# A change to a kernel

A Trainium2 kernel in Tile. Each change is traced through the code before it is run; then its result is given, and at the end why.

## The inputs

From the reference program:

~~~python
D_MODEL = 1024
BATCH = 1
SEQ = 1024
DEPTH = 1
GRID_W = 64
CTX_LEN = 256
D_POOL = 1024
POOL_GROUPS = 4
POOL_WINDOWS = (2, 4, 8, 16)
POOL_GW = D_POOL // POOL_GROUPS
D_LRU = 1024
LRU_BLOCKS = 8
LRU_BW = D_LRU // LRU_BLOCKS
LRU_CONV_W = 4
LRU_C = 8.0
D_FF = 3 * D_MODEL
FFN_CONV_W = 3
N_MOD = 6
EPS = 1e-6
D_IN = D_POOL + 2 * D_LRU + 2 * D_MODEL
SPLITS = (D_POOL, D_POOL + D_LRU, D_POOL + 2 * D_LRU, D_POOL + 2 * D_LRU + D_MODEL)
kernel_name = 'hybrid_pool_rglru_convffn_dit_block'
_drawn_inputs = setup_inputs
def setup_inputs(seed: int = 0) -> dict:
    key = jax.random.key(seed)
    ks = jax.random.split(key, 32)
    f32 = jnp.float32
    def nrm(k, shape, scale):
        return jax.random.normal(k, shape, f32) * scale
    p_lam = jax.random.uniform(ks[19], (DEPTH, 2, D_LRU), f32, 0.9, 0.999)
    return {
        'x': nrm(ks[0], (BATCH, SEQ, D_MODEL), 1.0),
        'c': nrm(ks[1], (BATCH, D_MODEL), 1.0),
        'ctx': nrm(ks[2], (BATCH, CTX_LEN, D_MODEL), 1.0),
        'c_ctx': nrm(ks[3], (D_MODEL,), 1.0),
        'w_mod': nrm(ks[4], (DEPTH, D_MODEL, N_MOD * D_MODEL), D_MODEL ** -0.5),
        'b_mod': nrm(ks[5], (DEPTH, N_MOD * D_MODEL), 0.01),
        'g_pre_mix': 1.0 + nrm(ks[6], (DEPTH, D_MODEL), 0.05),
        'g_post_mix': 1.0 + nrm(ks[7], (DEPTH, D_MODEL), 0.05),
        'g_pre_ffn': 1.0 + nrm(ks[8], (DEPTH, D_MODEL), 0.05),
        'g_post_ffn': 1.0 + nrm(ks[9], (DEPTH, D_MODEL), 0.05),
        'w_in': nrm(ks[10], (DEPTH, D_MODEL, D_IN), D_MODEL ** -0.5),
        'pool_w': nrm(ks[11], (DEPTH, POOL_GROUPS, POOL_GW, POOL_GW), POOL_GW ** -0.5),
        'pool_scale': 1.0 + nrm(ks[12], (DEPTH, D_POOL), 0.1),
        'lru_conv_w': nrm(ks[13], (DEPTH, LRU_CONV_W, D_LRU), LRU_CONV_W ** -0.5),
        'lru_conv_b': nrm(ks[14], (DEPTH, D_LRU), 0.01),
        'lru_wa': nrm(ks[15], (DEPTH, 2, LRU_BLOCKS, LRU_BW, LRU_BW), LRU_BW ** -0.5),
        'lru_ba': nrm(ks[16], (DEPTH, 2, D_LRU), 0.01),
        'lru_wx': nrm(ks[17], (DEPTH, 2, LRU_BLOCKS, LRU_BW, LRU_BW), LRU_BW ** -0.5),
        'lru_bx': nrm(ks[18], (DEPTH, 2, D_LRU), 0.01),
        'lru_lambda': jnp.log(p_lam) - jnp.log1p(-p_lam),
        'w_proj_pool': nrm(ks[20], (DEPTH, D_POOL, D_MODEL), D_POOL ** -0.5),
        'w_proj_lru': nrm(ks[21], (DEPTH, D_LRU, D_MODEL), D_LRU ** -0.5),
        'w_out': nrm(ks[22], (DEPTH, D_MODEL, D_MODEL), D_MODEL ** -0.5),
        'w_up': nrm(ks[23], (DEPTH, D_MODEL, 2 * D_FF), D_MODEL ** -0.5),
        'ffn_conv_w': nrm(ks[24], (DEPTH, FFN_CONV_W, FFN_CONV_W, 1, D_FF), 1.0 / FFN_CONV_W),
        'ffn_conv_b': nrm(ks[25], (DEPTH, D_FF), 0.01),
        'w_down': nrm(ks[26], (DEPTH, D_FF, D_MODEL), D_FF ** -0.5),
    }
def setup_inputs(seed=0):
    import zlib
    import numpy as np
    out = dict(_drawn_inputs(seed))
    spreads = {}
    factors = {'ctx': 22.851,
     'b_mod': 3.164,
     'lru_conv_b': 6.088,
     'lru_ba': 64.0,
     'lru_bx': 39.628,
     'ffn_conv_b': 8.0}
    for name, (base, spread) in spreads.items():
        noise = np.random.default_rng([zlib.crc32(name.encode()), seed]).standard_normal(out[name].shape)
        drawn = base * np.exp(spread * noise) if base else spread * noise
        out[name] = __import__('jax').numpy.asarray(drawn.astype(out[name].dtype))
    for name, factor in factors.items():
        out[name] = (out[name] * factor).astype(out[name].dtype)
    return out
~~~

## The kernel

This version passes the check below.

~~~python
from contextlib import ExitStack
import concourse.bass as bass
import concourse.tile as tile
from concourse import mybir
from concourse.masks import make_identity
from concourse._compat import with_exitstack
F32 = mybir.dt.float32
F32R = mybir.dt.float32r
AF = mybir.ActivationFunctionType
ALU = mybir.AluOpType
PSUM = bass.MemoryType.PSUM
D = 1024
SEQ = 1024
CTX = 256
P = 128
KT = 8
ROWS = 16
COLS = 64
NF = 24
NB = 8
WINDOWS = (2, 4, 8, 16)
EPS = 1e-6
SX = SEQ + CTX
_VEC_PARTS = [
    ("b_mod", 16), ("g_pre_mix", 8), ("pool_scale", 8), ("lru_conv_w", 32), ("lru_conv_b", 8),
    ("lru_ba", 16), ("lru_bx", 16), ("lam", 16), ("ffn_conv_w", 216), ("ffn_conv_b", 24), ("cc", 16),
]
VOFF = {}
_o = 0
for _n, _w in _VEC_PARTS:
    VOFF[_n] = _o
    _o += _w
NV = _o
@with_exitstack
def block_kernel(ctx: ExitStack, tc: tile.TileContext, x, cx, vecs, rowv, icnt, w_mod, w_in, pool_w,
                 lru_w, w_pp, w_pl, w_out, w_up, w_down, out):
    nc = tc.nc
    V, A, G, T = nc.vector, nc.scalar, nc.gpsimd, nc.tensor
    cpool = ctx.enter_context(tc.tile_pool(name="cpool", bufs=1))
    gpool = ctx.enter_context(tc.tile_pool(name="gpool", bufs=1))
    small = ctx.enter_context(tc.tile_pool(name="small", bufs=1))
    H = lambda name: gpool.tile([P, 2, KT, 2, 512], F32R, name=name, tag="H")
    vec = cpool.tile([P, NV], F32, name="vec")
    nc.sync.dma_start(vec, vecs)
    def vcol(name, i, n=1):
        return vec[:, VOFF[name] + i:VOFF[name] + i + n]
    ident = cpool.tile([P, P], F32, name="ident")
    make_identity(nc, ident)
    yl_d = tc.dram_tile([KT, P, 2, SEQ], F32R, name="yl_d")
    yp_d = tc.dram_tile([KT, P, 2, SEQ], F32R, name="yp_d")
    sg_d = tc.dram_tile([KT, P, 2, SEQ], F32, name="sg_d")
    gl_d = tc.dram_tile([KT, P, SEQ], F32, name="gl_d")
    m_d = tc.dram_tile([KT, P, 2, SEQ], F32R, name="m_d")
    x1_d = tc.dram_tile([SEQ, D], F32, name="x1_d")
    ga2_d = tc.dram_tile([1, D], F32, name="ga2_d")
    nm = [0]
    def uid(s):
        nm[0] += 1
        return f"{s}{nm[0]}"
    def f32(ap):
        return ap.bitcast(F32)
    def split(hi, lo, src):
        A.copy(hi, src)
        V.tensor_sub(lo, src, f32(hi))
    def load_w(src, n=1024, tag="whl", shape=None, bufs=3, pool=None):
        raw = gpool.tile([P, n], F32, name=uid("raw"), tag="raw", bufs=3)
        nc.sync.dma_start(raw, src)
        w = (pool or gpool).tile([P, 2, n], F32R, name=uid("whl"), tag=tag, bufs=bufs)
        split(w[:, 0, :], w[:, 1, :], raw)
        return w
    def rstd_of(ss, n):
        nb = 3 if n == 1 else 1
        ms = small.tile([P, n], F32, name=uid("ms"), tag=f"ms{n}", bufs=nb)
        V.tensor_scalar(ms, ss, 1.0 / D, EPS, op0=ALU.mult, op1=ALU.add)
        y = small.tile([P, n], F32, name=uid("rs"), tag=f"rs{n}", bufs=nb)
        A.activation(y, ms, AF.Sqrt)
        V.reciprocal(y, y)
        q = small.tile([P, n], F32, name=uid("q"), tag=f"q{n}", bufs=nb)
        V.tensor_mul(q, y, y)
        V.tensor_mul(q, q, ms)
        V.tensor_scalar(q, q, -0.5, 1.5, op0=ALU.mult, op1=ALU.add)
        V.tensor_mul(y, y, q)
        return y
    cs = cpool.tile([P, KT, 2], F32, name="cs")
    ccv = vcol("cc", 0, 16).rearrange("p (k s) -> p k s", s=2)
    S1 = cpool.tile([P, KT, 2], F32, name="S1")
    B1 = cpool.tile([P, KT, 2], F32, name="B1")
    n4 = cpool.tile([P, 16], F32, name="n4")
    p4 = cpool.tile([P, 16], F32, name="p4")
    n8 = cpool.tile([P, 16], F32, name="n8")
    hba = vcol("lru_ba", 0, 32)
    def normed_rows(src, pool, tag, bufs, xT_of, psum, ptag, pbufs, n_tok):
        tiles = []
        ss = small.tile([P, n_tok], F32, name=uid("ss"), tag=f"ss{n_tok}")
        for j in range(n_tok):
            xs = pool.tile([P, D], F32, name=uid("xs"), tag=tag, bufs=bufs)
            nc.sync.dma_start(xs, src[j * P:(j + 1) * P, :])
            junk = psum.tile([P, D], F32, name=uid("jk"), tag=ptag, bufs=pbufs)
            A.activation(junk, xs, AF.Square, accum_out=ss[:, j:j + 1])
            tiles.append(xs)
        r = rstd_of(ss, n_tok)
        for j, xs in enumerate(tiles):
            V.tensor_scalar(xs, xs, r[:, j:j + 1], None, op0=ALU.mult)
            pt = psum.tile([P, KT, P], F32, name=uid("pt"), tag=ptag, bufs=pbufs)
            for k in range(KT):
                T.transpose(pt[:, k, :], xs[:, k * P:(k + 1) * P], ident)
            xT_of(j, pt)
    hx = H("hx")
    with tc.tile_pool(name="z0", bufs=1, reuse_waits="tile") as zp, \
            tc.tile_pool(name="z0p", bufs=1, space=PSUM, reuse_waits="tile") as pp:
        sg = small.tile([P, 16], F32, name="sgc", tag="t16")
        A.activation(sg, vcol("cc", 0, 16), AF.Sigmoid)
        V.tensor_mul(cs, ccv, sg.rearrange("p (k s) -> p k s", s=2))
        csr = zp.tile([P, 2, KT, 2], F32R, name="csr", tag="csr")
        split(csr[:, 0], csr[:, 1], cs)
        lam = vcol("lam", 0, 16)
        tt = lambda s: small.tile([P, 16], F32, name=uid(s), tag=s, bufs=1)
        e = tt("sp_e")
        V.tensor_scalar(e, lam, -1.0, None, op0=ALU.mult)
        V.tensor_tensor(e, e, lam, op=ALU.min)
        A.activation(e, e, AF.Exp)
        u1 = tt("sp_u")
        V.tensor_scalar(u1, e, 1.0, None, op0=ALU.add)
        l1 = tt("sp_l")
        A.activation(l1, u1, AF.Ln)
        V.tensor_scalar(u1, u1, -1.0, None, op0=ALU.add)
        eq = tt("sp_q")
        V.tensor_scalar(eq, u1, 0.0, None, op0=ALU.is_equal)
        V.tensor_add(u1, u1, eq)
        V.reciprocal(u1, u1)
        V.tensor_mul(l1, l1, u1)
        V.tensor_add(l1, l1, eq)
        V.tensor_mul(l1, l1, e)
        V.tensor_scalar(u1, lam, -1.0, 0.0, op0=ALU.mult, op1=ALU.max)
        V.tensor_add(l1, l1, u1)
        V.tensor_scalar(p4, l1, 4.0, None, op0=ALU.mult)
        V.tensor_scalar(n4, l1, -4.0, None, op0=ALU.mult)
        V.tensor_scalar(n8, l1, -8.0, None, op0=ALU.mult)
        V.tensor_scalar(hba, hba, 0.5, None, op0=ALU.mult)
        xT = [zp.tile([P, KT, 512], F32, name=f"xT{h}", tag=f"xT{h}") for h in range(2)]
        def put(h):
            def f(j, pt):
                A.copy(xT[h][:, :, j * P:(j + 1) * P], pt)
            return f
        normed_rows(x[0:512, :], zp, "xs", 4, put(0), pp, "pt", 1, 4)
        mp = pp.tile([2, 4, 512], F32, name="mp", tag="mp")
        for k in range(KT):
            for jj in range(2):
                wm = zp.tile([P, 1024], F32, name=uid("wm"), tag="wm", bufs=4)
                nc.sync.dma_start(wm, w_mod[k * P:(k + 1) * P, jj * 1024:(jj + 1) * 1024])
                wmr = zp.tile([P, 2, 1024], F32R, name=uid("wmr"), tag="wmr", bufs=3)
                split(wmr[:, 0, :], wmr[:, 1, :], wm)
                for i, (ci, wi) in enumerate(((0, 0), (0, 1), (1, 0))):
                    for j in range(2):
                        T.matmul(mp[:, 2 * jj + j, :], csr[:, ci, k, :], wmr[:, wi, j * 512:(j + 1) * 512],
                                 start=(k == 0 and i == 0), stop=(k == KT - 1 and i == 2))
        msb = zp.tile([2, 4, 512], F32, name="msb", tag="msb")
        A.copy(msb[:, 0:2, :], mp[:, 0:2, :])
        V.tensor_copy(msb[:, 2:4, :], mp[:, 2:4, :])
        mt = pp.tile([P, 16, 2], F32, name="mt", tag="mt")
        msf = msb.rearrange("p a b -> p (a b)")
        for j in range(16):
            T.transpose(mt[:, j, :], msf[:, j * P:(j + 1) * P], ident[0:2, 0:2])
        bm = vcol("b_mod", 0, 16)
        V.tensor_add(B1, mt[:, 0:8, :], bm[:, 0:8].unsqueeze(2).to_broadcast([P, 8, 2]))
        sc = small.tile([P, KT, 2], F32, name="sc", tag="scv")
        V.tensor_add(sc, mt[:, 8:16, :], bm[:, 8:16].unsqueeze(2).to_broadcast([P, 8, 2]))
        V.scalar_tensor_tensor(S1, sc, 1.0, vcol("g_pre_mix", 0, 8).unsqueeze(2).to_broadcast([P, 8, 2]),
                               op0=ALU.add, op1=ALU.mult)
        def modulate(dst_hi, dst_lo, src, k, which):
            A.activation(dst_hi, src, AF.Identity, scale=S1[:, k, which:which + 1], bias=B1[:, k, which:which + 1])
            V.tensor_scalar(src, src, S1[:, k, which:which + 1], B1[:, k, which:which + 1],
                            op0=ALU.mult, op1=ALU.add)
            V.tensor_sub(dst_lo, src, f32(dst_hi))
        for k in range(KT):
            modulate(hx[:, 0, k, 0, :], hx[:, 0, k, 1, :], xT[0][:, k, :], k, 0)
        normed_rows(x[512:1024, :], zp, "xs", 4, put(1), pp, "pt", 1, 4)
        for k in range(KT):
            modulate(hx[:, 1, k, 0, :], hx[:, 1, k, 1, :], xT[1][:, k, :], k, 0)
    def unit_mm(ps, w, act, n_act=2, extra=None):
        wv = w.rearrange("p h (k c) -> p h k c", c=P)
        for k in range(KT):
            for i, (wi, ai) in enumerate(((0, 0), (0, 1), (1, 0))):
                st, sp = (k == 0 and i == 0), (k == KT - 1 and i == 2)
                for h in range(n_act):
                    T.matmul(ps[:, h * 512:(h + 1) * 512], wv[:, wi, k, :], act(h, k, ai), start=st, stop=sp)
                if extra is not None:
                    T.matmul(extra[0], wv[:, wi, k, :], extra[1](k, ai), start=st, stop=sp)
    hx_act = lambda h, k, i: hx[:, h, k, i, :]
    with tc.tile_pool(name="z1", bufs=1, reuse_waits="tile") as zp, \
            tc.tile_pool(name="z1p", bufs=2, space=PSUM, reuse_waits="tile") as pp:
        def gate_unit(which, c):
            w = load_w(w_in[24 + 8 * which + c])
            ps = pp.tile([P, SEQ], F32, name=uid("pg"), tag="pu")
            unit_mm(ps, w, hx_act)
            s = zp.tile([P, SEQ], F32, name=uid("sg"), tag="sg", bufs=2)
            A.activation(s, ps, AF.Tanh, scale=0.5)
            G.dma_start(sg_d[c, :, which, :], s)
        for g in (3, 2, 1, 0):
            w = WINDOWS[g]
            inv = gpool.tile([P, SEQ], F32, name=uid("inv"), tag="raw", bufs=3)
            nc.sync.dma_start(inv, icnt[g:g + 1, :].to_broadcast([P, SEQ]))
            pw = load_w(pool_w[g], 512, tag="pw", bufs=2, pool=zp).rearrange("p h (o k c) -> p h o k c", o=2, k=2)
            ds = []
            for ci in range(2):
                c = 2 * g + ci
                wt = load_w(w_in[c])
                ps = pp.tile([P, SEQ], F32, name=uid("pu"), tag="pu")
                unit_mm(ps, wt, hx_act)
                pr = w // 2
                nr = ROWS + w - 1
                up = zp.tile([P, nr, COLS], F32, name=uid("up"), tag="up", bufs=2)
                G.memset(up[:, 0:pr, :], 0.0)
                if nr > pr + ROWS:
                    G.memset(up[:, pr + ROWS:nr, :], 0.0)
                A.copy(up[:, pr:pr + ROWS, :], ps.rearrange("p (r w) -> p r w", w=COLS))
                ncl = COLS + w - 1
                q = zp.tile([P, ROWS, ncl], F32, name=uid("q"), tag="q", bufs=2)
                G.memset(q[:, :, 0:pr], 0.0)
                if ncl > pr + COLS:
                    G.memset(q[:, :, pr + COLS:ncl], 0.0)
                xa = zp.tile([P, 2048], F32, name=uid("xa"), tag="xa", bufs=2)
                cur, n, step = up, nr, 1
                while step < w:
                    n -= step
                    if 2 * step == w:
                        dst = q[:, :, pr:pr + COLS]
                    else:
                        dst = xa[:, 0:n * COLS].rearrange("p (r w) -> p r w", w=COLS)
                    V.tensor_add(dst, cur[:, 0:n, :], cur[:, step:step + n, :])
                    cur, step = dst, 2 * step
                n, step = ncl, 1
                xv = xa[:, 0:SEQ].rearrange("p (r w) -> p r w", w=COLS)
                while step < w:
                    n -= step
                    dst = xv if 2 * step == w else q[:, :, 0:n]
                    V.tensor_add(dst, q[:, :, 0:n], q[:, :, step:step + n])
                    step *= 2
                V.tensor_mul(xa[:, 0:SEQ], xa[:, 0:SEQ], inv)
                V.tensor_sub(xv, xv, up[:, pr:pr + ROWS, :])
                d = zp.tile([P, 2, SEQ], F32R, name=uid("d"), tag="d", bufs=3)
                split(d[:, 0, :], d[:, 1, :], xa[:, 0:SEQ])
                ds.append(d)
                wu = load_w(w_in[16 + c])
                pu = pp.tile([P, SEQ], F32, name=uid("pu"), tag="pu")
                unit_mm(pu, wu, hx_act)
                gl = zp.tile([P, SEQ], F32, name=uid("gl"), tag="sg", bufs=2)
                A.activation(gl, pu, AF.Gelu_apprx_tanh)
                G.dma_start(gl_d[c], gl)
                if g >= 2:
                    gate_unit(0, c)
            for o in range(2):
                c = 2 * g + o
                ps = pp.tile([P, SEQ], F32, name=uid("pw"), tag="py")
                for k in range(2):
                    for i, (wi, ai) in enumerate(((0, 0), (0, 1), (1, 0))):
                        for h in range(2):
                            T.matmul(ps[:, h * 512:(h + 1) * 512], pw[:, wi, o, k, :],
                                     ds[k][:, ai, h * 512:(h + 1) * 512],
                                     start=(k == 0 and i == 0), stop=(k == 1 and i == 2))
                yp = zp.tile([P, 2, SEQ], F32R, name=uid("yp"), tag="yp", bufs=2)
                A.activation(yp[:, 0, :], ps, AF.Copy, scale=vcol("pool_scale", c))
                V.scalar_tensor_tensor(yp[:, 1, :], ps, vcol("pool_scale", c), f32(yp[:, 0, :]),
                                       op0=ALU.mult, op1=ALU.subtract)
                G.dma_start(yp_d[c], yp)
    with tc.tile_pool(name="z2", bufs=1, reuse_waits="tile") as zp, \
            tc.tile_pool(name="z2p", bufs=1, space=PSUM, reuse_waits="tile") as pp:
        hc = [zp.tile([P, KT, CTX], F32R, name=f"hc{i}", tag=f"hc{i}") for i in range(2)]
        xcT = zp.tile([P, KT, CTX], F32, name="xcT", tag="ylp")
        def putc(j, pt):
            A.copy(xcT[:, :, j * P:(j + 1) * P], pt)
        normed_rows(cx, zp, "sg", 2, putc, pp, "pu", 2, 2)
        for k in range(KT):
            modulate(hc[0][:, k, :], hc[1][:, k, :], xcT[:, k, :], k, 1)
        hc_act = lambda k, i: hc[i][:, k, :]
        def gate_unit(which, c):
            w = load_w(w_in[24 + 8 * which + c])
            ps = pp.tile([P, SEQ], F32, name=uid("pg"), tag="pu", bufs=2)
            unit_mm(ps, w, hx_act)
            s = zp.tile([P, SEQ], F32, name=uid("sg"), tag="sg", bufs=2)
            A.activation(s, ps, AF.Tanh, scale=0.5)
            G.dma_start(sg_d[c, :, which, :], s)
        LC = SEQ
        def lru(c):
            wt = load_w(w_in[8 + c])
            wg = load_w(lru_w[c], 512, tag="wg", bufs=1, pool=zp).rearrange("p h (m c) -> p h m c", c=P)
            ps = pp.tile([P, SEQ], F32, name=uid("pu"), tag="pu", bufs=2)
            pc = pp.tile([P, CTX], F32, name=uid("pc"), tag="pc", bufs=2)
            unit_mm(ps, wt, hx_act, extra=(pc, hc_act))
            xc = zp.tile([P, SX], F32, name=uid("xc"), tag="xc", bufs=2)
            cw = lambda j: vcol("lru_conv_w", j * 8 + c)
            for o, n, p in ((0, SEQ, ps), (LC, CTX, pc)):
                A.activation(xc[:, o:o + n], p, AF.Identity, scale=cw(2), bias=vcol("lru_conv_b", c))
                for j, s in ((0, 2), (1, 1)):
                    V.scalar_tensor_tensor(xc[:, o + s:o + n], p[:, 0:n - s], cw(j), xc[:, o + s:o + n],
                                           op0=ALU.mult, op1=ALU.add)
                V.scalar_tensor_tensor(xc[:, o:o + n - 1], p[:, 1:n], cw(3), xc[:, o:o + n - 1],
                                       op0=ALU.mult, op1=ALU.add)
            xp = zp.tile([P, 2, SX], F32R, name=uid("xp"), tag="xp", bufs=1)
            split(xp[:, 0, :], xp[:, 1, :], xc)
            gl = zp.tile([P, SEQ], F32, name=uid("gl"), tag="gl", bufs=1)
            nc.sync.dma_start(gl, gl_d[c])
            hs = []
            th2 = zp.tile([P, 2, SX], F32, name=uid("th"), tag="th", bufs=1)
            rs, is_ = [], []
            for d in range(2):
                gates = []
                for m, boff, tag in ((d, 0, "r"), (2 + d, 16, "i")):
                    pg = pp.tile([P, SEQ], F32, name=uid("pg"), tag="pg", bufs=1)
                    pgc = pp.tile([P, CTX], F32, name=uid("pc"), tag="pc", bufs=2)
                    for i, (wi, ai) in enumerate(((0, 0), (0, 1), (1, 0))):
                        for h in range(2):
                            T.matmul(pg[:, h * 512:(h + 1) * 512], wg[:, wi, m, :],
                                     xp[:, ai, h * 512:(h + 1) * 512], start=(i == 0), stop=(i == 2))
                        T.matmul(pgc, wg[:, wi, m, :], xp[:, ai, LC:SX], start=(i == 0), stop=(i == 2))
                    t = zp.tile([P, SX], F32, name=uid(tag), tag=tag, bufs=3 if tag == "i" else 2)
                    bc = hba[:, boff + d * 8 + c:boff + d * 8 + c + 1]
                    A.activation(t[:, 0:SEQ], pg, AF.Tanh, scale=0.5, bias=bc)
                    A.activation(t[:, LC:SX], pgc, AF.Tanh, scale=0.5, bias=bc)
                    gates.append(t)
                r, i_ = gates
                rs.append(r)
                is_.append(i_)
                cv = lambda t: t[:, d * 8 + c:d * 8 + c + 1]
                V.scalar_tensor_tensor(i_, i_, 1.0, xc, op0=ALU.add, op1=ALU.mult)
                th = th2[:, d, :]
                A.activation(th, r, AF.Tanh, scale=cv(p4), bias=cv(p4))
                a2 = zp.tile([P, SX], F32, name=uid("a2"), tag="a2", bufs=1)
                A.activation(a2, r, AF.Exp, scale=cv(n8), bias=cv(n8))
                A.activation(r, r, AF.Exp, scale=cv(n4), bias=cv(n4))
                V.scalar_tensor_tensor(th, a2, 1.0, th, op0=ALU.add, op1=ALU.mult)
            A.activation(th2, th2, AF.Sqrt, scale=0.25)
            for d in range(2):
                r, i_, th = rs[d], is_[d], th2[:, d, :]
                V.tensor_mul(th, th, i_)
                if d == 0:
                    V.tensor_tensor_scan(i_[:, LC:SX], r[:, LC:SX], th[:, LC:SX], 0.0, op0=ALU.mult, op1=ALU.add)
                    V.tensor_tensor_scan(i_[:, 0:SEQ], r[:, 0:SEQ], th[:, 0:SEQ], i_[:, SX - 1:SX],
                                         op0=ALU.mult, op1=ALU.add)
                else:
                    rv = lambda t, a, b: t[:, a:b][:, ::-1]
                    V.tensor_tensor_scan(rv(i_, LC, SX), rv(r, LC, SX), rv(th, LC, SX), 0.0,
                                         op0=ALU.mult, op1=ALU.add)
                    V.tensor_tensor_scan(rv(i_, 0, SEQ), rv(r, 0, SEQ), rv(th, 0, SEQ), i_[:, LC:LC + 1],
                                         op0=ALU.mult, op1=ALU.add)
                hs.append(i_)
            y = hs[0][:, 0:SEQ]
            V.tensor_add(y, y, hs[1][:, 0:SEQ])
            V.tensor_mul(y, y, gl)
            yl = zp.tile([P, 2, SEQ], F32R, name=uid("yl"), tag="ylp")
            split(yl[:, 0, :], yl[:, 1, :], y)
            G.dma_start(yl_d[c], yl)
        gq = [(0, c) for c in range(4)] + [(1, c) for c in range(KT)]
        for c in range(KT):
            lru(c)
            for _ in range(2 if c % 4 != 3 and c > 0 else 1):
                if len(gq) > 2:
                    gate_unit(*gq.pop(0))
        for q in gq:
            gate_unit(*q)
    hy = H("hy")
    pq = ctx.enter_context(tc.tile_pool(name="pq", bufs=1, space=PSUM, reuse_waits="tile"))
    def pbank(tag, shape=None):
        return pq.tile(shape or [P, D], F32, name=uid("p" + tag), tag=tag, bufs=2 if tag == "b" else 1)
    with tc.tile_pool(name="pj", bufs=1, reuse_waits="tile") as zp:
        yps = []
        for c in range(KT):
            t = zp.tile([P, 2, SEQ], F32R, name=uid("yps"), tag="big", bufs=8)
            G.dma_start(t, yp_d[c])
            yps.append(t)
        for c in range(KT):
            for i in range(2):
                G.dma_start(hy[:, :, c, i, :], yl_d[c, :, i, :].rearrange("p (h t) -> p h t", h=2))
        sgs, mps = {}, {}
        def pp_unit(c):
            s = zp.tile([P, 2, SEQ], F32, name=uid("sgp"), tag="sgp", bufs=2)
            nc.sync.dma_start(s, sg_d[c])
            w = load_w(w_pp[c])
            ps = pbank("cd"[c % 2])
            unit_mm(ps, w, lambda h, k, i: yps[k][:, i, h * 512:(h + 1) * 512])
            V.scalar_tensor_tensor(s[:, 0, :], s[:, 0, :], 1.0, ps, op0=ALU.add, op1=ALU.mult)
            sgs[c] = s
        def pl_unit(c):
            s = sgs.pop(c)
            w = load_w(w_pl[c])
            ps = pbank("b")
            unit_mm(ps, w, lambda h, k, i: hy[:, h, k, i, :])
            V.scalar_tensor_tensor(s[:, 1, :], s[:, 1, :], 1.0, ps, op0=ALU.add, op1=ALU.mult)
            V.tensor_add(s[:, 0, :], s[:, 0, :], s[:, 1, :])
            mh = zp.tile([P, SEQ], F32R, name=uid("mh"), tag="mq", bufs=2)
            ml = zp.tile([P, SEQ], F32R, name=uid("ml"), tag="mq", bufs=2)
            A.activation(mh, s[:, 0, :], AF.Copy, scale=0.5)
            V.scalar_tensor_tensor(ml, s[:, 0, :], 0.5, f32(mh), op0=ALU.mult, op1=ALU.subtract)
            G.dma_start(m_d[c, :, 0, :], mh)
            G.dma_start(m_d[c, :, 1, :], ml)
            return mh, ml
        ones = cpool.tile([P, P], F32, name="ones")
        G.memset(ones, 1.0)
        acc = [zp.tile([P, D], F32, name=f"macc{j}", tag=f"macc{j}") for j in range(4)]
        def mod_part(k):
            for j in range(4):
                raw = gpool.tile([P, D], F32, name=uid("rawm"), tag="raw", bufs=3)
                nc.sync.dma_start(raw, w_mod[k * P:(k + 1) * P, (2 + j) * D:(3 + j) * D])
                if k == 0:
                    V.tensor_scalar(acc[j], raw, cs[:, k, 0:1], None, op0=ALU.mult)
                else:
                    V.scalar_tensor_tensor(acc[j], raw, cs[:, k, 0:1], acc[j], op0=ALU.mult, op1=ALU.add)
        for c in range(4):
            pp_unit(c)
        for c in range(KT):
            m_last = pl_unit(c)
            if c + 4 < KT:
                pp_unit(c + 4)
            mod_part(c)
        def row_bc(i):
            t = gpool.tile([P, D], F32, name=uid("rowb"), tag="raw", bufs=3)
            nc.sync.dma_start(t, rowv[i:i + 1, :].to_broadcast([P, D]))
            return t
        for j in range(4):
            ps = pbank("cd"[j % 2])
            for h in range(2):
                T.matmul(ps[:, h * 512:(h + 1) * 512], ones, acc[j][:, h * 512:(h + 1) * 512],
                         start=True, stop=True)
            V.tensor_add(acc[j], ps, row_bc(j))
            if j == 0:
                V.tensor_mul(acc[j], acc[j], row_bc(4))
            elif j == 2:
                V.scalar_tensor_tensor(acc[j], acc[j], 1.0, row_bc(5), op0=ALU.add, op1=ALU.mult)
            elif j == 3:
                V.tensor_mul(acc[j], acc[j], row_bc(6))
                G.dma_start(ga2_d, acc[j][0:1, :])
        ga1g, B2, S2 = acc[0], acc[1], acc[2]
        wo = []
        for k in range(KT):
            wo.append(load_w(w_out[k * P:(k + 1) * P, :], tag="big", bufs=8, pool=zp))
        h2 = H("h2")
        for t in range(8):
            mh = zp.tile([P, 2, KT, P], F32R, name=uid("mH"), tag="sgp", bufs=2)
            nl = KT - 1 if t < 2 else KT
            for i in range(2):
                G.dma_start(mh[:, i, 0:nl, :], m_d[0:nl, :, i, t * P:(t + 1) * P].rearrange("c p s -> p c s"))
                if t < 2:
                    V.tensor_copy(mh[:, i, nl, :], f32(m_last[i][:, t * P:(t + 1) * P]))
            ps = pbank("b")
            for k in range(KT):
                for i, (ai, wi) in enumerate(((0, 0), (0, 1), (1, 0))):
                    for h in range(2):
                        T.matmul(ps[:, h * 512:(h + 1) * 512], mh[:, ai, k, :], wo[k][:, wi, h * 512:(h + 1) * 512],
                                 start=(k == 0 and i == 0), stop=(k == KT - 1 and i == 2))
            xr = gpool.tile([P, D], F32, name=uid("xr"), tag="raw", bufs=3)
            nc.sync.dma_start(xr, x[t * P:(t + 1) * P, :])
            xo = zp.tile([P, D], F32, name=uid("xo"), tag="mq", bufs=2)
            ss = small.tile([P, 1], F32, name=uid("ss"), tag="ss1", bufs=3)
            A.activation(xo, ps, AF.Square, accum_out=ss)
            r = rstd_of(ss, 1)
            V.scalar_tensor_tensor(xo, ps, r[:, 0:1], ga1g, op0=ALU.mult, op1=ALU.mult)
            V.tensor_add(xr, xr, xo)
            G.dma_start(x1_d[t * P:(t + 1) * P, :], xr)
            ss = small.tile([P, 1], F32, name=uid("ss"), tag="ss1", bufs=3)
            A.activation(xo, xr, AF.Square, accum_out=ss)
            r = rstd_of(ss, 1)
            V.scalar_tensor_tensor(xo, xr, r[:, 0:1], S2, op0=ALU.mult, op1=ALU.mult)
            V.tensor_add(xo, xo, B2)
            pt = pbank("c", [P, KT, P])
            for k in range(KT):
                T.transpose(pt[:, k, :], xo[:, k * P:(k + 1) * P], ident)
            hs_, o = t // 4, (t % 4) * P
            A.copy(h2[:, hs_, :, 0, o:o + P], pt)
            V.tensor_sub(h2[:, hs_, :, 1, o:o + P], pt, f32(h2[:, hs_, :, 0, o:o + P]))
    with tc.tile_pool(name="ff", bufs=1, reuse_waits="tile") as zp:
        facc = [zp.tile([P, D], F32, name=f"facc{t}", tag=f"facc{t}") for t in range(8)]
        gu = {}
        def up_unit(f):
            wgt = load_w(w_up[f])
            pg = pbank("b" if f == 0 else "c")
            wu = load_w(w_up[NF + f])
            pu = pbank("d")
            act = lambda h, k, i: h2[:, h, k, i, :]
            def half(ps, w, h):
                wv = w.rearrange("p h (k c) -> p h k c", c=P)
                for k in range(KT):
                    for i, (wi, ai) in enumerate(((0, 0), (0, 1), (1, 0))):
                        T.matmul(ps[:, h * 512:(h + 1) * 512], wv[:, wi, k, :], act(h, k, ai),
                                 start=(k == 0 and i == 0), stop=(k == KT - 1 and i == 2))
            if f == 0:
                half(pg, wgt, 0)
                half(pu, wu, 0)
                half(pg, wgt, 1)
                half(pu, wu, 1)
            else:
                unit_mm(pg, wgt, act)
                unit_mm(pu, wu, act)
            gc = zp.tile([P, 2, SEQ], F32, name=uid("gc"), tag="gc", bufs=3)
            cw = lambda i, j: vcol("ffn_conv_w", (i * 3 + j) * NF + f)
            A.copy(gc[:, 0, :], pg)
            A.activation(gc[:, 1, :], pg, AF.Identity, scale=cw(1, 1), bias=vcol("ffn_conv_b", f))
            gv = gc[:, 0, :].rearrange("p (r w) -> p r w", w=COLS)
            cv = gc[:, 1, :].rearrange("p (r w) -> p r w", w=COLS)
            for i in range(3):
                for j in range(3):
                    if i == 1 and j == 1:
                        continue
                    dr, dc = i - 1, j - 1
                    r0, r1 = max(0, -dr), ROWS - max(0, dr)
                    c0, c1 = max(0, -dc), COLS - max(0, dc)
                    o = cv[:, r0:r1, c0:c1]
                    V.scalar_tensor_tensor(o, gv[:, r0 + dr:r1 + dr, c0 + dc:c1 + dc], cw(i, j), o,
                                           op0=ALU.mult, op1=ALU.add)
            A.activation(gc[:, 0, :], gc[:, 1, :], AF.Gelu_apprx_tanh)
            V.tensor_mul(gc[:, 1, :], gc[:, 0, :], pu)
            g2 = zp.tile([P, 2, SEQ], F32R, name=uid("gu"), tag="gu", bufs=4)
            split(g2[:, 0, :], g2[:, 1, :], gc[:, 1, :])
            gu[f] = g2
        def down(fs):
            ws = [load_w(w_down[f * P:(f + 1) * P, :], tag="wd", bufs=2, pool=zp) for f in fs]
            first, last = fs[0] == 0, fs[-1] == NF - 1
            ga = None
            if last:
                ga = zp.tile([P, D], F32, name="ga2g", tag="gc", bufs=3)
                nc.sync.dma_start(ga, ga2_d.to_broadcast([P, D]))
            for t in range(8):
                ps = pbank("b")
                n = 3 * len(fs)
                for q, f in enumerate(fs):
                    for i, (ai, wi) in enumerate(((0, 0), (0, 1), (1, 0))):
                        for h in range(2):
                            T.matmul(ps[:, h * 512:(h + 1) * 512], gu[f][:, ai, t * P:(t + 1) * P],
                                     ws[q][:, wi, h * 512:(h + 1) * 512],
                                     start=(q == 0 and i == 0), stop=(q * 3 + i == n - 1))
                if first:
                    A.copy(facc[t], ps)
                    continue
                V.tensor_add(facc[t], facc[t], ps)
                if last:
                    xr = gpool.tile([P, D], F32, name=uid("xr"), tag="raw", bufs=3)
                    nc.sync.dma_start(xr, x1_d[t * P:(t + 1) * P, :])
                    ss = small.tile([P, 1], F32, name=uid("ss"), tag="ss1", bufs=3)
                    jk = zp.tile([P, D], F32, name=uid("jk"), tag="gc", bufs=3)
                    A.activation(jk, facc[t], AF.Square, accum_out=ss)
                    r = rstd_of(ss, 1)
                    V.scalar_tensor_tensor(facc[t], facc[t], r[:, 0:1], ga, op0=ALU.mult, op1=ALU.mult)
                    (V if t in (1, 3, 5, 7) else G).tensor_add(xr, xr, facc[t])
                    nc.sync.dma_start(out[t * P:(t + 1) * P, :], xr)
        for f in range(NF):
            up_unit(f)
            if f % 2 == 1 and f >= 3:
                down((f - 3, f - 2))
        down((NF - 2, NF - 1))
_ORDER = ["x", "cx", "vecs", "rowv", "icnt", "w_mod", "w_in", "pool_w", "lru_w", "w_pp", "w_pl",
          "w_out", "w_up", "w_down"]
def _layout(inputs):
    import numpy as np
    a = {k: np.asarray(v) for k, v in inputs.items()}
    def units(w):
        n = w.shape[1] // P
        return np.ascontiguousarray(w.reshape(KT, P, n, P).transpose(2, 1, 0, 3).reshape(n, P, KT * P))
    def cols(v):
        v = v.reshape(-1, P)
        return v.T
    parts = {
        "b_mod": cols(a["b_mod"][0][:2 * D]),
        "g_pre_mix": cols(a["g_pre_mix"][0]),
        "pool_scale": cols(a["pool_scale"][0]),
        "lru_conv_w": cols(a["lru_conv_w"][0]),
        "lru_conv_b": cols(a["lru_conv_b"][0]),
        "lru_ba": cols(a["lru_ba"][0]),
        "lru_bx": cols(a["lru_bx"][0]),
        "lam": cols(a["lru_lambda"][0]),
        "ffn_conv_w": cols(a["ffn_conv_w"][0]),
        "ffn_conv_b": cols(a["ffn_conv_b"][0]),
        "cc": np.stack([a["c"][0].reshape(KT, P), a["c_ctx"].reshape(KT, P)], axis=2).transpose(1, 0, 2).reshape(P, 16),
    }
    vecs = np.ascontiguousarray(np.concatenate([parts[n] for n, _ in _VEC_PARTS], axis=1))
    rowv = np.ascontiguousarray(np.stack(
        [a["b_mod"][0][(2 + j) * D:(3 + j) * D] for j in range(4)]
        + [a["g_post_mix"][0], a["g_pre_ffn"][0], a["g_post_ffn"][0]]))
    icnt = np.zeros((4, SEQ), np.float32)
    for g, w in enumerate(WINDOWS):
        def cnt(n):
            p = np.arange(n)
            return np.clip(p + w - w // 2, 0, n) - np.clip(p - w // 2, 0, n)
        icnt[g] = (1.0 / (cnt(ROWS)[:, None] * cnt(COLS)[None, :])).reshape(-1).astype(np.float32)
    pw = a["pool_w"][0].reshape(4, 2, P, 2, P).transpose(0, 2, 3, 1, 4).reshape(4, P, 512)
    wa, wx = a["lru_wa"][0], a["lru_wx"][0]
    lw = np.stack([wa[0], wa[1], wx[0], wx[1]], axis=2).reshape(NB, P, 512)
    return {
        "x": np.ascontiguousarray(a["x"][0]), "cx": np.ascontiguousarray(a["ctx"][0]),
        "vecs": vecs, "rowv": rowv, "icnt": icnt,
        "w_mod": np.ascontiguousarray(a["w_mod"][0]), "w_in": units(a["w_in"][0]),
        "pool_w": np.ascontiguousarray(pw), "lru_w": np.ascontiguousarray(lw),
        "w_pp": units(a["w_proj_pool"][0]), "w_pl": units(a["w_proj_lru"][0]),
        "w_out": np.ascontiguousarray(a["w_out"][0]), "w_up": units(a["w_up"][0]),
        "w_down": np.ascontiguousarray(a["w_down"][0]),
    }
def kernel(**inputs):
    import numpy as np
    import concourse.bacc as _bacc
    from concourse.bass_utils import run_bass_kernel_spmd as _run
    nc = _bacc.Bacc("TRN2", target_bir_lowering=False, num_devices=1)
    data = _layout(inputs)
    arrays, args = {}, []
    for name in _ORDER:
        arr = data[name]
        arrays[f"in_{name}_dram"] = arr
        args.append(nc.dram_tensor(f"in_{name}_dram", arr.shape, mybir.dt.from_np(arr.dtype), kind="ExternalInput").ap())
    args.append(nc.dram_tensor("out_0_dram", (SEQ, D), F32, kind="ExternalOutput").ap())
    with tile.TileContext(nc) as tc:
        block_kernel(tc, *args)
    r = _run(nc, [arrays], core_ids=[0])
    return np.asarray(r.results[0]["out_0_dram"]).reshape(1, SEQ, D)
~~~

## The check

Each version is built for the chip and then run in the instruction-level simulator with its race detector on. The run must end, and the outputs must be finite and agree with the reference within bounds. A version can fail by a data race, a semaphore race, a deadlock, NaN or inf, wrong values, a read of memory that it has not written, or a refusal by the build. The simulator fills memory that was never written with NaN and refuses most reads of bytes that still belong to an earlier tile. Tile gives a tile its slot at its first write; tiles of one tag take their slots in the order in which the code first writes them, while other ready work may be reordered; a deadlock over slots is found when the kernel is built.

## Change 1, to the kernel above

~~~diff
--- before.py
+++ after.py
@@ -106,6 +106,9 @@
                 T.transpose(pt[:, k, :], xs[:, k * P:(k + 1) * P], ident)
             xT_of(j, pt)
     hx = H("hx")
+    zctx = tc.tile_pool(name="zc", bufs=1, reuse_waits="tile")
+    zc = zctx.__enter__()
+    hc = [zc.tile([P, KT, CTX], F32R, name=f"hc{i}", tag=f"hc{i}") for i in range(2)]
     with tc.tile_pool(name="z0", bufs=1, reuse_waits="tile") as zp, \
             tc.tile_pool(name="z0p", bufs=1, space=PSUM, reuse_waits="tile") as pp:
         sg = small.tile([P, 16], F32, name="sgc", tag="t16")
@@ -146,9 +149,9 @@
         mp = pp.tile([2, 4, 512], F32, name="mp", tag="mp")
         for k in range(KT):
             for jj in range(2):
-                wm = zp.tile([P, 1024], F32, name=uid("wm"), tag="wm", bufs=4)
+                wm = zp.tile([P, 1024], F32, name=uid("wm"), tag="wm", bufs=3)
                 nc.sync.dma_start(wm, w_mod[k * P:(k + 1) * P, jj * 1024:(jj + 1) * 1024])
-                wmr = zp.tile([P, 2, 1024], F32R, name=uid("wmr"), tag="wmr", bufs=3)
+                wmr = zp.tile([P, 2, 1024], F32R, name=uid("wmr"), tag="wmr", bufs=2)
                 split(wmr[:, 0, :], wmr[:, 1, :], wm)
                 for i, (ci, wi) in enumerate(((0, 0), (0, 1), (1, 0))):
                     for j in range(2):
@@ -177,8 +180,21 @@
         normed_rows(x[512:1024, :], zp, "xs", 4, put(1), pp, "pt", 1, 4)
         for k in range(KT):
             modulate(hx[:, 1, k, 0, :], hx[:, 1, k, 1, :], xT[1][:, k, :], k, 0)
-    def unit_mm(ps, w, act, n_act=2, extra=None):
+        xcT = zp.tile([P, KT, CTX], F32, name="xcT", tag="msb")
+        def putc(j, pt):
+            A.copy(xcT[:, :, j * P:(j + 1) * P], pt[:, :, :])
+        normed_rows(cx, zp, "xs", 4, putc, pp, "pt", 1, 2)
+        for k in range(KT):
+            modulate(hc[0][:, k, :], hc[1][:, k, :], xcT[:, k, :], k, 1)
+    def unit_mm(ps, w, act, n_act=2, extra=None, half_outer=False):
         wv = w.rearrange("p h (k c) -> p h k c", c=P)
+        if half_outer:
+            for h in range(n_act):
+                for k in range(KT):
+                    for i, (wi, ai) in enumerate(((0, 0), (0, 1), (1, 0))):
+                        T.matmul(ps[:, h * 512:(h + 1) * 512], wv[:, wi, k, :], act(h, k, ai),
+                                 start=(k == 0 and i == 0), stop=(k == KT - 1 and i == 2))
+            return
         for k in range(KT):
             for i, (wi, ai) in enumerate(((0, 0), (0, 1), (1, 0))):
                 st, sp = (k == 0 and i == 0), (k == KT - 1 and i == 2)
@@ -188,12 +204,13 @@
                     T.matmul(extra[0], wv[:, wi, k, :], extra[1](k, ai), start=st, stop=sp)
     hx_act = lambda h, k, i: hx[:, h, k, i, :]
     with tc.tile_pool(name="z1", bufs=1, reuse_waits="tile") as zp, \
-            tc.tile_pool(name="z1p", bufs=2, space=PSUM, reuse_waits="tile") as pp:
+            tc.tile_pool(name="z1p", bufs=3, space=PSUM, reuse_waits="tile") as pp:
+        n_unit = [0]
         def gate_unit(which, c):
             w = load_w(w_in[24 + 8 * which + c])
             ps = pp.tile([P, SEQ], F32, name=uid("pg"), tag="pu")
             unit_mm(ps, w, hx_act)
-            s = zp.tile([P, SEQ], F32, name=uid("sg"), tag="sg", bufs=2)
+            s = zp.tile([P, SEQ], F32, name=uid("sg"), tag="sg", bufs=3)
             A.activation(s, ps, AF.Tanh, scale=0.5)
             G.dma_start(sg_d[c, :, which, :], s)
         for g in (3, 2, 1, 0):
@@ -206,7 +223,8 @@
                 c = 2 * g + ci
                 wt = load_w(w_in[c])
                 ps = pp.tile([P, SEQ], F32, name=uid("pu"), tag="pu")
-                unit_mm(ps, wt, hx_act)
+                n_unit[0] += 1
+                unit_mm(ps, wt, hx_act, half_outer=n_unit[0] <= 2)
                 pr = w // 2
                 nr = ROWS + w - 1
                 up = zp.tile([P, nr, COLS], F32, name=uid("up"), tag="up", bufs=2)
@@ -238,40 +256,33 @@
                     step *= 2
                 V.tensor_mul(xa[:, 0:SEQ], xa[:, 0:SEQ], inv)
                 V.tensor_sub(xv, xv, up[:, pr:pr + ROWS, :])
-                d = zp.tile([P, 2, SEQ], F32R, name=uid("d"), tag="d", bufs=3)
+                d = zp.tile([P, 2, SEQ], F32R, name=uid("d"), tag="d", bufs=2)
                 split(d[:, 0, :], d[:, 1, :], xa[:, 0:SEQ])
                 ds.append(d)
                 wu = load_w(w_in[16 + c])
                 pu = pp.tile([P, SEQ], F32, name=uid("pu"), tag="pu")
-                unit_mm(pu, wu, hx_act)
-                gl = zp.tile([P, SEQ], F32, name=uid("gl"), tag="sg", bufs=2)
+                unit_mm(pu, wu, hx_act, half_outer=n_unit[0] <= 2)
+                gl = zp.tile([P, SEQ], F32, name=uid("gl"), tag="sg", bufs=3)
                 A.activation(gl, pu, AF.Gelu_apprx_tanh)
                 G.dma_start(gl_d[c], gl)
                 if g >= 2:
                     gate_unit(0, c)
             for o in range(2):
                 c = 2 * g + o
-                ps = pp.tile([P, SEQ], F32, name=uid("pw"), tag="py")
+                ps = pp.tile([P, SEQ], F32, name=uid("pw"), tag="py", bufs=1)
                 for k in range(2):
                     for i, (wi, ai) in enumerate(((0, 0), (0, 1), (1, 0))):
                         for h in range(2):
                             T.matmul(ps[:, h * 512:(h + 1) * 512], pw[:, wi, o, k, :],
                                      ds[k][:, ai, h * 512:(h + 1) * 512],
                                      start=(k == 0 and i == 0), stop=(k == 1 and i == 2))
-                yp = zp.tile([P, 2, SEQ], F32R, name=uid("yp"), tag="yp", bufs=2)
+                yp = zp.tile([P, 2, SEQ], F32R, name=uid("yp"), tag="yp", bufs=1)
                 A.activation(yp[:, 0, :], ps, AF.Copy, scale=vcol("pool_scale", c))
                 V.scalar_tensor_tensor(yp[:, 1, :], ps, vcol("pool_scale", c), f32(yp[:, 0, :]),
                                        op0=ALU.mult, op1=ALU.subtract)
                 G.dma_start(yp_d[c], yp)
     with tc.tile_pool(name="z2", bufs=1, reuse_waits="tile") as zp, \
             tc.tile_pool(name="z2p", bufs=1, space=PSUM, reuse_waits="tile") as pp:
-        hc = [zp.tile([P, KT, CTX], F32R, name=f"hc{i}", tag=f"hc{i}") for i in range(2)]
-        xcT = zp.tile([P, KT, CTX], F32, name="xcT", tag="ylp")
-        def putc(j, pt):
-            A.copy(xcT[:, :, j * P:(j + 1) * P], pt)
-        normed_rows(cx, zp, "sg", 2, putc, pp, "pu", 2, 2)
-        for k in range(KT):
-            modulate(hc[0][:, k, :], hc[1][:, k, :], xcT[:, k, :], k, 1)
         hc_act = lambda k, i: hc[i][:, k, :]
         def gate_unit(which, c):
             w = load_w(w_in[24 + 8 * which + c])
@@ -354,10 +365,11 @@
         for c in range(KT):
             lru(c)
             for _ in range(2 if c % 4 != 3 and c > 0 else 1):
-                if len(gq) > 2:
+                if len(gq) > 4:
                     gate_unit(*gq.pop(0))
         for q in gq:
             gate_unit(*q)
+    zctx.__exit__(None, None, None)
     hy = H("hy")
     pq = ctx.enter_context(tc.tile_pool(name="pq", bufs=1, space=PSUM, reuse_waits="tile"))
     def pbank(tag, shape=None):
@@ -405,18 +417,11 @@
                     V.tensor_scalar(acc[j], raw, cs[:, k, 0:1], None, op0=ALU.mult)
                 else:
                     V.scalar_tensor_tensor(acc[j], raw, cs[:, k, 0:1], acc[j], op0=ALU.mult, op1=ALU.add)
-        for c in range(4):
-            pp_unit(c)
-        for c in range(KT):
-            m_last = pl_unit(c)
-            if c + 4 < KT:
-                pp_unit(c + 4)
-            mod_part(c)
         def row_bc(i):
             t = gpool.tile([P, D], F32, name=uid("rowb"), tag="raw", bufs=3)
             nc.sync.dma_start(t, rowv[i:i + 1, :].to_broadcast([P, D]))
             return t
-        for j in range(4):
+        def mod_row(j):
             ps = pbank("cd"[j % 2])
             for h in range(2):
                 T.matmul(ps[:, h * 512:(h + 1) * 512], ones, acc[j][:, h * 512:(h + 1) * 512],
@@ -429,10 +434,22 @@
             elif j == 3:
                 V.tensor_mul(acc[j], acc[j], row_bc(6))
                 G.dma_start(ga2_d, acc[j][0:1, :])
+        wo = []
+        for c in range(4):
+            pp_unit(c)
+        for c in range(KT):
+            m_last = pl_unit(c)
+            if c < 4:
+                mod_part(2 * c)
+                pp_unit(c + 4)
+                mod_part(2 * c + 1)
+            elif c == 4:
+                for j in range(4):
+                    mod_row(j)
+            if c >= 4 and c < 6:
+                for k in range(4 * c - 16, 4 * c - 12):
+                    wo.append(load_w(w_out[k * P:(k + 1) * P, :], tag="big", bufs=8, pool=zp))
         ga1g, B2, S2 = acc[0], acc[1], acc[2]
-        wo = []
-        for k in range(KT):
-            wo.append(load_w(w_out[k * P:(k + 1) * P, :], tag="big", bufs=8, pool=zp))
         h2 = H("h2")
         for t in range(8):
             mh = zp.tile([P, 2, KT, P], F32R, name=uid("mH"), tag="sgp", bufs=2)
@@ -518,6 +535,15 @@
             if last:
                 ga = zp.tile([P, D], F32, name="ga2g", tag="gc", bufs=3)
                 nc.sync.dma_start(ga, ga2_d.to_broadcast([P, D]))
+                xrs = []
+                for q in range(3):
+                    t2 = gpool.tile([P, 2, D], F32, name=uid("xr"), tag="whl", bufs=3)
+                    nc.sync.dma_start(t2, x1_d[2 * q * P:2 * (q + 1) * P, :].rearrange("(a p) d -> p a d", p=P))
+                    xrs += [t2[:, 0, :], t2[:, 1, :]]
+                for t in (6, 7):
+                    t1 = gpool.tile([P, D], F32, name=uid("xr"), tag="raw", bufs=3)
+                    nc.sync.dma_start(t1, x1_d[t * P:(t + 1) * P, :])
+                    xrs.append(t1)
             for t in range(8):
                 ps = pbank("b")
                 n = 3 * len(fs)
@@ -532,14 +558,13 @@
                     continue
                 V.tensor_add(facc[t], facc[t], ps)
                 if last:
-                    xr = gpool.tile([P, D], F32, name=uid("xr"), tag="raw", bufs=3)
-                    nc.sync.dma_start(xr, x1_d[t * P:(t + 1) * P, :])
+                    xr = xrs[t]
                     ss = small.tile([P, 1], F32, name=uid("ss"), tag="ss1", bufs=3)
                     jk = zp.tile([P, D], F32, name=uid("jk"), tag="gc", bufs=3)
                     A.activation(jk, facc[t], AF.Square, accum_out=ss)
                     r = rstd_of(ss, 1)
                     V.scalar_tensor_tensor(facc[t], facc[t], r[:, 0:1], ga, op0=ALU.mult, op1=ALU.mult)
-                    (V if t in (1, 3, 5, 7) else G).tensor_add(xr, xr, facc[t])
+                    (V if t == 7 else G).tensor_add(xr, xr, facc[t])
                     nc.sync.dma_start(out[t * P:(t + 1) * P, :], xr)
         for f in range(NF):
             up_unit(f)
~~~

### Trace

1. Hunks in order.
- New pool `zc` with `hc` (2 × 8 KiB per partition), live from before z0 to after z2.
- z0: `wm` bufs 4→3, `wmr` 3→2; context norm moved in, `xcT` on tag `msb`.
- `unit_mm` gains `half_outer`.
- z1: PSUM pool bufs 3, `py` 1; `sg` 3, `d` 2, `yp` 1.
- z2: context norm removed; gate threshold 4; `zctx` exit.
- - pj: `mod_row` and the `wo` loads move into the c loop.
- ff: `x1_d` prefetch on tags `whl` and `raw`; final add goes mostly to G.

2. Pool nesting. `zc` opens after `small` and before z0, and closes after z2 and before `pq`. That is stack order. `hc` is written by `modulate(..., k, 1)` for k = 0..7 in z0 and read through `hc_act` in `lru`.

3. z0 slots. `xcT` [P,8,256] is 8 KiB, equal to `msb` (2048 floats). The last readers of `msb` are the `mt` transposes, which need nothing from `xcT`, so the slot is released. `normed_rows(cx, ..., 2)` holds 2 of the 4 `xs` slots. Tag `pt` serves `junk` and `pt` in turn, as in the two earlier calls. The loop over j = 0, 1 fills `xcT` columns 0:256. z0 PSUM is unchanged at 2+4+1 = 7 banks. Each `wm` and `wmr` is consumed inside its own trip, so 3 and 2 slots are enough.

4. SBUF sums in KiB. gpool: H 64, raw 12, whl 24 = 100. cpool and `small` come to about 4. z0: xT 32, xs 16, wm 12, wmr 16, msb 8, plus zc 16 = 100, against 32+16+16+24+8 = 96 before. In bytes per partition: gpool 102400; z0 plus zc 102400 plus `csr` 128; vec 376×4 = 1504; ident 512; ones 512; cs, S1, B1, n4, p4, n8 384. The `small` tags (about 20 slots at 64 bytes or less) stay near 1 KiB. The total is about 208,900, under the roughly 212,992 that the Trainium skill's SBUF page gives as usable.
z1: pw 8, up 2×7936 B = 15.5, q 2×5056 B = 9.9, xa 16, d 16, sg 12, yp 8 = 85.4, plus 16 = 101.4; about 210,300 bytes in all. The passing pj holds big 64, sgp 16, mq 8, macc 16 = 104, which is more. z2 only moves `hc` between pools. Space fits.

5. z1 PSUM and slots. `pu` 3×2 banks plus `py` 2 = 8 banks. `ds` holds two `d` tiles per group, and group g's `pw` matmuls release both before the next group writes. `yp` and `py` with one slot serialise o = 0, 1. `half_outer` puts h = 0 and h = 1 in separate banks, each opened by `start=(k == 0 and i == 0)`. The sums are the same.

6. z2 gates. Pops per c are 1,2,2,1,… and stop when `len(gq)` is 4: the length runs 11, 9, 7, 6, then 4 after c = 4. The tail loop runs the last four, so all 12 are written.

7. Does the pj reorder jam tag `sgp` (2 slots)? `pp_unit(0..3)` precede `pl_unit(0)`, so s2's write waits for s0's release, which `pl_unit(0)` gives. That requires `pl_unit(0)` to get `raw` and `whl` slots while `pp_unit(2)` and `pp_unit(3)` are stalled. By hand: whl w0..w3, then pl0. w2's and w3's matmuls need PSUM `c` and `d`, which the multiplies of units 0 and 1 release. So w2 and w3 are consumed and pl0's weight loads. `pl_unit(0)` uses tag `b`, frees s0, and s2 proceeds.

8. The new order in `raw`: pl0, mod0 ×4, pp4, mod1 ×4, pl1. Raws are consumed by `split` or by `mod_part`. The split of pp4 needs a whl slot among (w3, pl0, pp4), and w2 has freed one. pp4's matmuls need `c`, held by unit 2 until its multiply, which needs s2, available after pl0. pl1 then loads and frees s1, so s3 proceeds and `d` is freed for pp5. pl2 needs s2, which is done, and so on. The whl order pl0, pp4, pl1, pp5 is the old one, and the `acc` slots are private. No cycle so far.

9. c = 4: `mod_row(0)` takes `c` after pp6. Unit 6's multiply needs s6, which needs s4 released by pl4, written earlier, so j = 0 proceeds. `mod_row(1)` takes `d` after pp7. Unit 7's multiply needs s7, which needs s5 released by `pl_unit(5)`, and that is written after the `mod_row` calls. Does pl5 get its raw? The raw order after pl4 is rowb0, rowb4 (j = 0), rowb1 (j = 1), rowb2, rowb5 (j = 2), rowb3, rowb6 (j = 3), wo0..3, pl5.

10. Running the three raw slots. rowb0 and rowb4 are consumed. rowb1 is read by `V.tensor_add(acc[j], ps, row_bc(j))`, whose `ps` is on `d`, so it is held: slot 1. j = 2 uses `c`, free after j = 0, so rowb2 and rowb5 pass through. rowb3 waits on `d` again and is held: slot 2. rowb6 is read by `V.tensor_mul(acc[j], acc[j], row_bc(6))` after that add and is held: slot 3. The wo0 raw finds no slot, and the pl5 raw comes behind it in tag order.

11. The cycle. `load_w(w_pl[5])` needs a raw slot. All three wait for `mod_row(1)` and `mod_row(3)`. Those wait for the single `d` slot (`bufs=2 if tag == "b" else 1`), held by unit 7's `ps`. Its reader, the multiply into `s[:, 0, :]`, needs s7's load. With `bufs=2`, s5 and s6 hold `sgp` once s4 is freed, and s5 is released only by `pl_unit(5)`. s6 needs `pl_unit(6)`, later still. First writes within a tag keep code order, so reordering cannot bring the pl5 raw ahead of rowb1, rowb3 and rowb6. Previously these rows came after all eight `pl_unit` calls, which kept the cycle open.

12. Remaining places. The `wo` loads cover k = 0..3 and 4..7; `big` slots free after pp7's matmuls. In ff, three `whl` tiles [P,2,1024] and two raws follow the last `load_w` and fit their slots. `xrs` indices 0..7 match the row blocks. The G add has only SBUF operands, which is legal.

13. Forecast. The slot cycle of step 11 holds on every schedule and is found when the kernel is built, before any simulation. The space sums fit narrowly, so a refusal for space ranks well below it. A deadlock is expected.

Verdict before the run: it deadlocks (chance of passing: 5 in 100).

### Result

The version deadlocked.

~~~text
DeadlockException: Deadlock detected!
Tile pd559_5064 (needed by I-5065, InstMatmult from kernel.py::427) is waiting for a slot of tag 'd' of pool 'pq' (bufs=1); all of that tag's slots are held by pd546_4931.
Tile sgp543_4924 (needed by I-4925, InstDMACopy from kernel.py::389) is waiting for a slot of tag 'sgp' of pool 'pj' (bufs=2); all of that tag's slots are held by sgp509_4638, sgp526_4781.
Tile raw567_5089 (needed by I-5090, InstDMACopy from kernel.py::67) is waiting for a slot of tag 'raw' of pool 'gpool' (bufs=3); all of that tag's slots are held by rowb560_5067, rowb565_5082, rowb566_5085.
If the tiles on a line above must be live at the same time, raise bufs= for their tag or give some of them another tag.
  line 632, in kernel: with tile.TileContext(nc) as tc:
~~~

## Trying a fix

Step 11 found this cycle. pd559 is `mod_row(1)` behind unit 7's pd546; unit 7's sgp543 waits on sgp509 (s5) and sgp526 (s6); wo0's raw567 waits on rowb560, rowb565, rowb566, with the raw of `pl_unit(5)` behind it. Here the rows are put behind that unit.

~~~diff
--- before.py
+++ after.py
@@ -444,5 +444,5 @@
                 pp_unit(c + 4)
                 mod_part(2 * c + 1)
-            elif c == 4:
+            elif c == 5:
                 for j in range(4):
                     mod_row(j)
~~~

At c = 4 only wo0..3 precede pl5 in `raw`; their `big` slots need only pp7's matmuls, which wait for unit 5's multiply. pl5 then frees s5, s7 loads, and unit 7 frees `d` before the rows ask for it. The wo4..7 raws follow consumed rows. No space or count changes. The remaining risk is a fault hidden behind the deadlock: the ff prefetch on `whl` and `raw`. Chance of passing: 88 in 100.

The patched version passed the check.

The pass bears out the order at `c == 5`, checked as one line and not run on a chip. It cures the fault for the check: `pl_unit(5)` no longer stands behind a row tile. It gives up placing the rows one unit earlier; calling them after the c loop, as the original kernel does, is another place. The forecast's "only wo0..3 precede pl5" leaves out the weight load of `pl_unit(4)`, also at `c = 4` and harmless.

## Why change 1 failed

The deciding rule comes from the check: a tile takes its slot at its first write, and first writes within a tag keep code order. Rows placed inside the loop must therefore either find their PSUM tag released by code written earlier, or leave the later code that releases it every slot it needs; here the rows held all three `raw` slots ahead of `pl_unit(5)`. The original kernel called the rows after all eight `pl_unit` calls, so every `sgp` release that a held PSUM tile depended on was already written.

On a chip. The build stops while the instructions are being ordered, so no program exists and nothing reaches a chip.

The trace in hindsight. The forecast was right. Steps 9 to 11 decided it and name all three waits of the message.

One count is false. Step 4 says "about 20 slots" for `small`; the code gives 26 (6 + 4 + 4 + 12). The space finding stands.

The patched version differs from the failing one only in the trip at which the rows are called. Its pass therefore settles, for the check, the finding of step 4 that the space fits (not its byte sums) and the findings of steps 2, 3, 5, 6 and 12. The trace named no second fault, and none appeared.

To carry over. When a block is hoisted into the middle of a pipelined loop, take each tag it allocates from, find the tile holding the slot at that point, and check whether its release depends on code written later. Then count the slots that the stalled block's own loads pin in a tag the later code also needs.
